# A change to a kernel

A Trainium2 kernel in Tile. Each change is traced through the code before it is run; then its result is given, and at the end why.

## The inputs

From the reference program:

~~~python
D_MODEL = 1024
BATCH = 1
SEQ = 512
DEPTH = 2
GRID_W = 64
CTX_LEN = 256
N_MIXERS = 3
Q_BLOCK = 128
ROPE_BASE = 10000.0
NORM_EPS = 1e-6
DIFF_DH = 64
DIFF_HEADS = D_MODEL // (2 * DIFF_DH)
GQA_DH = 128
GQA_HEADS = D_MODEL // GQA_DH
GQA_KV_HEADS = max(GQA_HEADS // 4, 1)
GQA_GROUP = GQA_HEADS // GQA_KV_HEADS
GLA_HEADS = 4
GLA_DK = D_MODEL // 2
GLA_DV = D_MODEL
GLA_DK_H = GLA_DK // GLA_HEADS
GLA_DV_H = GLA_DV // GLA_HEADS
GLA_GATE_RANK = 16
GLA_TAU = 16.0
GLA_CHUNK = 64
FFN_HIDDEN = ((8 * D_MODEL // 3 + 255) // 256) * 256
N_A = len(range(0, DEPTH, N_MIXERS))
N_B = len(range(1, DEPTH, N_MIXERS))
N_C = len(range(2, DEPTH, N_MIXERS))
kernel_name = 'hybrid_diff_gqa_gla_prefix_dit'
~~~

The reference program's inputs, by name, type and shape:

~~~text
x: float32 [1, 512, 1024]
c: float32 [1, 1024]
ctx: float32 [1, 256, 1024]
c_ctx: float32 [1024]
ada_w: float32 [2, 1024, 6144]
ada_b: float32 [2, 6144]
norm1_g: float32 [2, 1024]
norm2_g: float32 [2, 1024]
ffn_w_gu: float32 [2, 1024, 5632]
ffn_w_down: float32 [2, 2816, 1024]
diff_w_in: float32 [1, 1024, 3072]
diff_w_out: float32 [1, 1024, 1024]
diff_q_norm: float32 [1, 64]
diff_k_norm: float32 [1, 64]
diff_lambda_q1: float32 [1, 64]
diff_lambda_k1: float32 [1, 64]
diff_lambda_q2: float32 [1, 64]
diff_lambda_k2: float32 [1, 64]
diff_subln: float32 [1, 128]
gqa_w_in: float32 [1, 1024, 1536]
gqa_w_out: float32 [1, 1024, 1024]
gqa_q_norm: float32 [1, 128]
gqa_k_norm: float32 [1, 128]
gla_w_in: float32 [0, 1024, 3072]
gla_gate_w1_fwd: float32 [0, 1024, 16]
gla_gate_w2_fwd: float32 [0, 16, 512]
gla_gate_b_fwd: float32 [0, 512]
gla_gate_w1_bwd: float32 [0, 1024, 16]
gla_gate_w2_bwd: float32 [0, 16, 512]
gla_gate_b_bwd: float32 [0, 512]
gla_out_norm: float32 [0, 256]
gla_w_out: float32 [0, 1024, 1024]
~~~

## The kernel

This version passes the check below. Parts that the changes do not touch are left out, as marked.

~~~python
import math
from contextlib import ExitStack, nullcontext
import concourse.bass as bass
import concourse.tile as tile
from concourse import mybir
from concourse.masks import make_identity
from concourse._compat import with_exitstack
F32 = mybir.dt.float32
F32R = mybir.dt.float32r
I32 = mybir.dt.int32
AF = mybir.ActivationFunctionType
ALU = mybir.AluOpType
AX = mybir.AxisListType
PSUM = bass.MemoryType.PSUM
P = 128
D = 1024
KC = D // P
SEQ = 512
CTX = 256
T = SEQ + CTX
NLAT = SEQ // P
NTB = T // P
HID = 2816
NHC = HID // P
# ... lines 25 to 29 left out
DIFF_DH = 64
DIFF_HEADS = D // (2 * DIFF_DH)
GQA_DH = 128
GQA_HEADS = D // GQA_DH
GQA_KV = max(GQA_HEADS // 4, 1)
GQA_GROUP = GQA_HEADS // GQA_KV
# ... lines 36 to 44 left out
):
    nc = tc.nc
    V, S, G, PE = nc.vector, nc.scalar, nc.gpsimd, nc.tensor
    def dma(dst, src, pin=False):
        d = nc.sync.dma_start(dst, src)
        if pin:
            tc.keep_in_program_order(d)
    const = ctx.enter_context(tc.tile_pool(name="const", bufs=1))
    rawp = ctx.enter_context(tc.tile_pool(name="rawp", bufs=3))
    small = ctx.enter_context(tc.tile_pool(name="small", bufs=3))
    adap = ctx.enter_context(tc.tile_pool(name="adap", bufs=2))
    psum = {
        name: ctx.enter_context(tc.tile_pool(name=f"ps{name}", bufs=2, space=PSUM, reuse_waits="tile"))
        for name in "SPT"
    }
    def raw_tile(name, k, n):
        t = rawp.tile([P, 2048], F32, tag="raw", name=name)
        return t[:, : k * n].rearrange("p (k n) -> p k n", k=k)
    def ps2(name):
        return psum["S"].tile([P, 2, 512], F32, tag="psS", name=name)
    def psb(name, pool="P"):
        return psum[pool].tile([P, 512], F32, tag=f"ps{pool}", name=name)
    pools = {}
    def slab(tag, dt, name, k=1):
        pool, bufs = pools[tag]
        t = pool.tile([P, 2048], dt, tag=tag, name=name, bufs=bufs)
        return t if k == 1 else t.rearrange("p (k n) -> p k n", k=k)
# ... lines 72 to 83 left out
    def mm3(ps, lhi, llo, rhi, rlo, start, stop):
        PE.matmul(ps, lhi, rhi, start=start, stop=False)
        PE.matmul(ps, lhi, rlo, start=False, stop=False)
        PE.matmul(ps, llo, rhi, start=False, stop=stop)
# ... lines 88 to 90 left out
        V.scalar_tensor_tensor(r, m, 1.5, r, op0=ALU.add, op1=ALU.mult)
    def rstd_start(ss, n, width, name):
        m = small.tile([P, width], F32, tag=f"m{width}", name=f"m_{name}")
        r = small.tile([P, width], F32, tag=f"r{width}", name=f"r_{name}")
        V.tensor_scalar(m, ss, 1.0 / n, EPS, op0=ALU.mult, op1=ALU.add)
        S.activation(r, m, AF.Ln)
        S.activation(r, r, AF.Exp, scale=-0.5)
# ... lines 98 to 102 left out
    def x_src(tb):
        return x_in[0, tb * P : (tb + 1) * P, :] if tb < NLAT else ctx_in[0, (tb - NLAT) * P : (tb - NLAT + 1) * P, :]
    class Part:
        def __init__(self, tiles, c0=0, n=None):
            self.tiles, self.cols, self.per = tiles, slice(c0, None if n is None else c0 + n), KC // len(tiles)
        def k(self, k, cols=None):
            return self.tiles[k // self.per][:, k % self.per, cols or self.cols]
        def q(self, q):
            k0 = 4 * q % self.per
            return self.tiles[4 * q // self.per][:, k0 : k0 + 4, self.cols]
    class Act:
        def __init__(self, pfx, lat, cx=None):
            self.t = {}
            self.t[0] = [Part([slab(t, F32R, f"{pfx}lat{h}{q}", 4) for q, t in enumerate(ts)]) for h, ts in zip("hl", lat)]
            if cx:
                self.t[1] = [Part([slab(t, F32R, f"{pfx}ctx{h}", KC)]) for h, t in zip("hl", cx)]
# ... lines 119 to 128 stand in the diff
    ap_e = ape_es.enter_context(tc.tile_pool(name="ape", bufs=1, reuse_waits="tile"))
    ap_v = ape_es.enter_context(tc.tile_pool(name="apv", bufs=1, reuse_waits="tile"))
    es = ExitStack()
    npool = es.enter_context(tc.tile_pool(name="np0", bufs=2, reuse_waits="tile"))
    tb_order = [4, 5, 0, 1, 2, 3]
    xt0 = {tb: npool.tile([P, D], F32, tag="xt", name=f"xt{tb}") for tb in tb_order[:2]}
    R_C, R_CC, R_SUB = 0, 8, 16
    rows_c = npool.tile([P, P], F32, tag="rowsc", name="rows_c", bufs=1)
    dma(rows_c[0:8, :], c_in.rearrange("o (k p) -> (o k) p", p=P))
    dma(rows_c[8:16, :], cctx_in.rearrange("(k p) -> k p", p=P))
    dma(rows_c[16:17, :], subln)
    for tb in tb_order[:2]:
        dma(xt0[tb], x_src(tb))
# ... lines 142 to 151 left out
    ps = psb("ps_rowsc", "T")
# ... lines 153 to 155 left out
    cond = const.tile([P, KC, 32], F32, name="cond")
# ... lines 157 to 167 left out
    def gate_load(which):
        g = slab("gate", F32, f"gate0{which}", 2)
        for s in range(2):
            dma(g[:, s, :], grow0[which, s].partition_broadcast(P))
        gates[0, which] = g
    def ada_gate(j):
        ev = ada_mm(0, j, "P")
        row = adap.tile([P, 512], F32, tag="adaev", name=f"adarow0_{j}")
        dma(row[0:2, :], ada_b[0, j * 512 : j * 512 + 512].partition_broadcast(2))
        ps = psb(f"ps_adag0_{j}")
# ... lines 178 to 180 left out
    def ada_steps(l, j, cs, pool, tag, accs):
        accs += [pool.tile([P, 512], F32, tag=tag, name=f"adacc{l}_{j}_{s}") for s in cs]
        for half in range(2):
# ... lines 184 to 193 left out
    def ada_acc(*args):
        accs = []
        for _ in ada_steps(*args, accs):
            pass
        return accs
    def ada_cols(l, j, accs):
        n = len(accs)
        ps = psb(f"ps_adac{l}_{j}")
        for i in range(4):
            for x, acc in enumerate(accs):
                PE.matmul(ps[:, i * n + x : i * n + x + 1], acc[:, i * P : (i + 1) * P], ones_m[:, 0:1], start=True, stop=True)
        b0 = R_B + l * 48 + 4 * j
        V.scalar_tensor_tensor(
            mod[l][:, 4 * j : 4 * j + 4, :n], ps[:, : 4 * n].rearrange("p (i s) -> p i s", i=4), float(P),
            cols[:, b0 : b0 + 4].unsqueeze(2).to_broadcast([P, 4, n]), op0=ALU.mult, op1=ALU.add)
        if j in (3, 9):
            ada_scale(l, j // 6, ns=n)
    def ada_row(l, j, dst, acc):
        row = adap.tile([P, 512], F32, tag="adaev", name=f"adarow{l}_{j}")
        dma(row[0:1, :], ada_b[l : l + 1, j * 512 : j * 512 + 512])
        ps = psb(f"ps_adar{l}_{j}")
        PE.matmul(ps[0:1, :], ones_m[:, 0:1], acc, start=True, stop=True)
        V.scalar_tensor_tensor(row[0:1, :], ps[0:1, :], float(P), row[0:1, :], op0=ALU.mult, op1=ALU.add)
        dma(dst, row[0:1, :])
    def ada_mm(l, j, bank, wp=()):
        ps = psb(f"ps_ada{l}_{j}", bank)
        for half in range(2):
            if half in wp:
                w = npool.tile([P, 4, 512], F32, tag="aw", name=f"adaw{l}_{j}_{half}", bufs=4)
# ... lines 223 to 230 left out
        ev = adap.tile([P, 512], F32, tag="adaev", name=f"adaev{l}_{j}")
        (S.copy if bank == "P" else V.tensor_copy)(ev, ps)
        return ev
    def ada_chunk(l, j, ev=None, bank="P", wp=()):
        if ev is None:
            ev = ada_mm(l, j, bank, wp)
# ... lines 237 to 243 left out
    def ada_scale(l, which, k0=0, nk=KC, ns=2):
# ... lines 245 to 253 left out
        S.activation(xs, xt, AF.Square, accum_out=ss)
        r = rstd_act(ss, D, 1, f"n{nm}")
        V.tensor_scalar(xs, xt, r, None, op0=ALU.mult)
        return xs
    def norm_t(xs, tb, l, which, banks=None):
# ... lines 259 to 264 left out
                pt = psb(nm, "T") if q or l + which == 2 else ps2(nm)[:, 0, :]
# ... lines 266 to 269 left out
    last_v, last_s, last_m = [None], [None], [None]
    def norm_mod(xs, src, tb, l, which, nv=4):
# ... lines 272 to 284 left out
    def norm_m(xs, src, tb, l, which, hi, lo, nv=4):
# ... lines 286 to 290 left out
    def norm_b(xs, tb, l, which, hi, lo, banks=None):
        norm_m(xs, norm_t(xs, tb, l, which, banks), tb, l, which, hi, lo)
    class Forms:
        def __init__(self, l, halves, tiles):
            self.l, self.halves, self.tiles, self.ht, self.late = l, halves, tiles, {}, []
        def put(self, name, j, src, eng):
            if name not in self.tiles:
                self.late.append((name, j, src, eng))
                return
            t, cs = self.tiles[name], slice(j * P, j * P + P)
            S.copy(t[:, 0, :, cs], src)
            last_v[0] = eng.tensor_sub(t[:, 1, :, cs], src, t[:, 0, :, cs])
        def rest(self, tiles):
            self.tiles.update(tiles)
            for a in sorted(self.late, key=lambda a: a[0]):
                self.put(*a)
        def done(self, xs, tb, banks=None):
            ht = norm_mod(xs, norm_t(xs, tb, self.l, 1, banks), tb, self.l, 1)
            half = 0 if tb in self.halves[0] else 1
            j = self.halves[half].index(tb)
            lo, hi = ht[:, 0:4, :], ht[:, 4:8, :]
            self.ht[half, j] = (lo, hi)
            if half == 0:
                self.put("b11", j, lo, V)
                self.put("b21", j, hi, G)
            else:
                b11, b21 = self.ht[0, j]
                self.put("b22", j, hi, G)
                V.tensor_sub(b11, lo, b11)
                self.put("t1", j, b11, V)
                V.tensor_sub(lo, hi, lo)
                V.tensor_sub(hi, hi, b11)
                self.put("t2", j, hi, G)
                V.tensor_sub(b21, b21, hi)
                self.put("t3", j, lo, V)
                self.put("t4", j, b21, G)
# ... lines 327 to 334 left out
    def o_acc(wt, act, ch, tb, ks, nm):
        ah, al = act.blk(tb)
        ps = psb(f"pso{nm}{ch}{tb}")
# ... lines 338 to 341 left out
    def out_proj(wt, tags, xt, act, tbs, w_dram, g, nm, after, part):
        for ch in range(2):
            if (ch, 0) not in wt:
                o_weights(wt, tags, w_dram, nm, ch)
            for tb in tbs if ch else [t for t in tbs if t not in part] + list(part):
# ... lines 347 to 349 left out
                cs = slice(ch * 512, ch * 512 + 512)
                tmp = xtp.tile([P, 512], F32, tag="xtmp", name=f"xo{nm}{ch}{tb}")
# ... lines 352 to 359 left out
    def ffn(l, xt, act, tbs, g, tags, mid, before, extra, after):
# ... lines 361 to 364 left out
        def down(pi, acts, wd, tbs=tbs):
            for tb in tbs:
                s = 0 if tb < NLAT else 1
                ts_ = slice(tb * P, (tb + 1) * P)
                for ch in range(2):
                    cs = slice(ch * 512, ch * 512 + 512)
# ... lines 371 to 374 left out
                    tmp = xtp.tile([P, 512], F32, tag="xtmp", name=f"xd{l}_{pi}_{tb}_{ch}")
# ... lines 376 to 379 left out
        sil = None
# ... lines 381 to 393 left out
        def load(hc):
            if hc < NHC:
                w = wraw[hc] = raw_tile(f"gu{l}_{hc}", KC, 256)
                for u in range(2):
                    c0 = u * HID + hc * P
                    dma(w[:, :, u * P : u * P + P], w_gu[l, :, c0 : c0 + P].rearrange("(k p) n -> p k n", p=P))
                if hc % PIECE == 0:
                    wraw[hc, "d"] = raw_tile(f"wd{l}_{hc}", PIECE, D)
                    dma(wraw[hc, "d"], w_down[l, hc * P : (hc + PIECE) * P, :].rearrange("(k p) n -> p k n", p=P))
        st = {}
# ... lines 404 to 408 left out
            return whi, wlo, ps2(f"psgu{nm}"), psb(f"psgc{nm}", "T") if ncx else None
# ... lines 410 to 419 left out
        def early(hc, segs):
# ... lines 421 to 423 left out
            half = [[(0, slice(i, i + 256))] for i in range(0, SEQ, 256)]
# ... lines 425 to 434 left out
        for pi, piece in enumerate(pieces):
            for ci, hc in enumerate(piece):
# ... lines 437 to 453 left out
                if sil is None:
                    sil = slab(tags["sil"], F32, f"sil{l}", 2)
# ... lines 456 to 459 left out
                if ci == 0:
                    if tags["a"] is None:
                        aa = slab(tags["al"], F32R, f"a{l}_{pi}", 4)
                        acts = [[aa[:, x * 2 + c, :] for c in range(2)] for x in range(2)]
                    else:
                        acts = []
                        for x in "hl":
                            t = slab(tags["a"] if x == "h" else tags["al"], F32R, f"a{x}{l}_{pi}")
                            acts.append([t[:, c * width : c * width + width] for c in range(2)])
                    wd = [slab("w", F32R, f"d{x}{l}_{pi}", 2) for x in "hl"]
                S.copy(acts[0][ci], sl)
                if hc == NHC - 1 and l + 1 < DEPTH:
                    tc.keep_in_program_order(S.preload_act_table_set("natural_log_exp_and_others"))
                last_v[0] = V.tensor_sub(acts[1][ci], sl, acts[0][ci])
                with tc.issue_after(last_s[0].ins) if pi == 1 else nullcontext():
                    split(wd[0][:, ci, :], wd[1][:, ci, :], wr[:, ci, :])
                if pending is not None:
                    if before is not None:
                        before()
                        before = None
                    cut = len(tbs) - (2 if pi == len(pieces) - 1 else 0)
                    if ci == 0:
                        down(*pending, tbs[:cut])
                    elif cut < len(tbs):
                        down(*pending, tbs[cut:])
            pending = (pi, acts, wd)
        down(*pending)
# ... lines 487 to 498 stand in the diff
        def load(hc):
            if hc < NHC and hc not in raw:
                w = raw[hc] = raw_tile(f"gu{l}_{hc}", KC, 256)
                for u in range(2):
                    c0 = u * HID + hc * P
                    dma(w[:, :, u * P : u * P + P], w_gu[l, :, c0 : c0 + P].rearrange("(k p) n -> p k n", p=P))
        def prep(hc, n):
            w = raw[hc]
            r11, r12, r21, r22 = [w[:, k : k + 4, u : u + P] for u in (0, P) for k in (0, 4)]
            s1 = st_tile(hc)
            if n == 5:
                adds[0].tensor_add(s1, r21, r22)
                adds[1].tensor_sub(r21, r11, r21)
            elif n == 6:
                adds[2].tensor_sub(r11, s1, r11)
            elif n == 3:
                adds[3].tensor_sub(r12, r12, r11)
            src = {1: r11, 2: r12, 5: s1, 6: r11, 3: r12, 7: r21, 4: r22}[n]
            if not wq:
                t = slab("w", F32R, f"wf{l}_{hc}_{n}", 2).rearrange("p a (x k n) -> p a x k n", x=2, k=4)
                wq.extend([t[:, 0], t[:, 1]])
            t = wform[hc, n] = wq.pop(0)
            S.copy(t[:, 0], src)
            (G if n == 4 else V).tensor_sub(t[:, 1], src, t[:, 0])
            if n == 4:
                load(hc + 3)
        def put(hc, half, src):
            dma(a_dram[hc, :, half, :], src)
        preps = [e for e in order if e]
        nprep, puts = 0, []
        for hc in range(3):
            load(hc)
        for i, e in enumerate(order):
            if e is None:
                mid()
                continue
            hc, n = e
            while nprep <= min(i + PLEAD, len(preps) - 1):
                prep(*preps[nprep])
                nprep += 1
            while puts and puts[0][0] <= i - 2:
                put(*puts.pop(0)[1:])
# ... lines 541 to 547 stand in the diff
            w, x = wform.pop((hc, n)), F.tiles[RHS[n]]
            for k in range(4):
                for a_, b_ in ((0, 0), (0, 1), (1, 0)):
                    last_m[0] = PE.matmul(
# ... lines 552 to 558 stand in the diff
                V.tensor_add(g1, ps, c1)
                S.activation(g1, g1, AF.Silu)
            elif n == 5:
                S.copy(c5, ps)
            elif n == 6:
                S.copy(c2, ps)
            elif n == 3:
                V.tensor_add(g2, ps, c2)
                S.activation(g2, g2, AF.Silu)
            elif n == 7:
                V.tensor_add(u2, ps, c5)
                last_v[0] = V.tensor_mul(g2, g2, u2)
                puts.append((i, hc, 1, g2))
# ... lines 572 to 607 stand in the diff
                if b == "S":
                    t = ps2(f"psd{l}_{tb}")
                    ps[tb] = [t[:, 0, :], t[:, 1, :]]
                else:
                    ps[tb] = [psb(f"psd{l}_{tb}_{ch}", b) for ch in range(2)]
# ... lines 613 to 638 stand in the diff
        for kh in range(2):
            w = raw_tile(f"dw{h}_{kh}", 4, 384)
            for i in range(3):
                dma(
                    w[:, :, i * P : (i + 1) * P],
                    dw_in[0, kh * 512 : kh * 512 + 512, i * D + h * P : i * D + h * P + P].rearrange("(k p) n -> p k n", p=P))
            wtile[h, "raw", kh] = w
    def d_split(h, kq):
        w = wtile[h, "raw", kq // 2][:, 2 * (kq % 2) : 2 * (kq % 2) + 2, :]
        hi = apw.tile([P, 2, 384], F32R, tag="dwh", name=f"dwh{h}_{kq}", bufs=WBUF)
        lo = apw.tile([P, 2, 384], F32R, tag="dwl", name=f"dwl{h}_{kq}", bufs=WBUF)
        S.copy(hi, w)
        for k in range(2):
            (V if h == 1 or h == 0 and k == 0 else G).tensor_sub(lo[:, k, :], w[:, k, :], hi[:, k, :])
        wtile[h, kq] = (hi, lo)
    ctab = ap_e.tile([P, 2, NTB, DIFF_DH], F32, name="ctab")
    stab = ap_e.tile([P, 2, NLAT, DIFF_DH], F32, name="stab")
    g64 = npool.tile([P, 2, DIFF_DH], F32, tag="g64", name="g64", bufs=1)
    def load_rows():
        rows = npool.tile([P, P], F32, tag="rowsn", name="rows_n", bufs=1)
        dma(rows[0:16, :], norm1_g.rearrange("l (k p) -> (l k) p", p=P))
        dma(rows[16:32, :], norm2_g.rearrange("l (k p) -> (l k) p", p=P))
        dma(rows[32:128, :], ada_b.rearrange("l (k p) -> (l k) p", p=P))
        ps = psb("ps_rows", "T")
# ... lines 663 to 672 left out
        V.reduce_sum(lsum, lprod, axis=AX.X)
        S.activation(lsum, lsum, AF.Exp)
        V.tensor_sub(lam, lsum[:, 0:1], lsum[:, 1:2])
        V.tensor_scalar(lam, lam, LAMBDA_INIT, None, op0=ALU.add)
# ... lines 677 to 693 left out
    def prep(tb):
        xs = norm_a(npool.tile([P, D], F32, tag="xs", name=f"xs{tb}"), xt0[tb], tb, 0, 0)
        pt = norm_t(xs, tb, 0, 0)
        xk = xt0[tb].rearrange("p (q k n) -> p q k n", q=2, n=P)
        V.tensor_copy(xk[:, 0], pt[0])
        S.copy(xk[:, 1], pt[1])
    for tb in tb_order[:2]:
# ... lines 701 to 712 left out
    ev0 = ada_mm(0, 0, "T", (0, 1))
    load_rows()
    ada_chunk(0, 0, ev=ev0, bank="T")
# ... lines 716 to 720 left out
    for tb in tb_order[:2]:
# ... lines 722 to 725 left out
    for tb in tb_order[:2]:
# ... lines 727 to 729 left out
        for e, tb in enumerate(tbs_):
            xt0[tb] = x2[:, e, :]
    for tb in tb_order[2:]:
# ... lines 733 to 735 left out
    for tb in tb_order[2:]:
        hi, lo = h0.blk(tb)
        if tb % 2 == 0:
            xsl = npool.tile([P, 2, D], F32, tag="aw", name=f"xs{tb}", bufs=4)
        xs = xsl[:, tb % 2, :]
        norm_b(norm_a(xs, xt0[tb], tb, 0, 0), tb, 0, 0, hi, lo)
    es.close()
    dram = ctx.enter_context(tc.tile_pool(name="dram", bufs=1, space=bass.MemoryType.DRAM))
# ... lines 744 to 746 left out
    ap = es.enter_context(tc.tile_pool(name="ap", bufs=1, reuse_waits="tile"))
    gates = {}
    grow0 = dram.tile([2, 2, D], F32, name="grow0")
    grow = dram.tile([2, D], F32, name="grow")
# ... lines 751 to 754 left out
    def mk_ada1(j):
        acc = lambda: ada_acc(1, j, (0, 1) if j < 4 else (0,), adap, "adaev")
        if j // 2 % 3 == 2:
            dst = grow[j // 6 : j // 6 + 1, (j % 2) * 512 : (j % 2) * 512 + 512]
            return acc, lambda accs: ada_row(1, j, dst, accs[0])
        return acc, lambda accs: ada_cols(1, j, accs)
    NB = NTB
    ktile, qtile, vtile, dst, pst, ot = {}, {}, {}, {}, {}, {}
    def d_proj(h, bi):
        tb = tb_order[bi]
        ah, al = h0.blk(tb)
        ps = psb(f"psp{h}_{tb}", "P")
# ... lines 767 to 776 left out
    def d_norm(h, bi):
        tb = tb_order[bi]
        qk = dst[h, bi]
        t1 = ap_e.tile([P, 4, DIFF_DH], F32, tag="t1", name=f"t1_{h}_{tb}", bufs=3)
        ss = small.tile([P, 4], F32, tag="ss4", name=f"ss4_{h}_{tb}")
        S.activation(t1, qk, AF.Square)
        V.reduce_sum(ss, t1, axis=AX.X)
        m_, r = rstd_start(ss, DIFF_DH, 4, f"qk{h}_{tb}")
        dst[h, bi] = (qk, t1, m_, r)
    def d_rope(h, bi):
        tb = tb_order[bi]
        qk, t1, m_, r = dst[h, bi]
# ... lines 789 to 793 left out
        if tb < NLAT:
            t2 = ap_e.tile([P, 4, DIFF_DH], F32, tag="t2", name=f"t2_{h}_{tb}")
            v5 = lambda t: t.rearrange("p g (a h q) -> p g a h q", a=2, h=2)
            for i in range(2):
                gs = slice(2 * i, 2 * i + 2)
                st = stab[:, i, tb].rearrange("p (a h q) -> p a h q", a=2, h=2)
# ... lines 800 to 805 left out
    def d_dup(h, bi):
        tb = tb_order[bi]
        t1 = dst[h, bi]
# ... lines 809 to 815 left out
        tb = tb_order[bi]
        khl, qd = dst.pop((h, bi))
        pk = psb(f"pkq{h}_{tb}", "T")
# ... lines 819 to 831 left out
        tb = tb_order[bi]
# ... lines 833 to 836 left out
                ps = psum["S"].tile([P, 2, 512], F32, tag="psS", name=f"pS{h}_{tb}_{m_}")
# ... lines 838 to 843 left out
            ps = psum["S"].tile([P, 2, 512], F32, tag="psS", name=f"pS{h}_{tb}")
# ... lines 845 to 850 left out
        tb = tb_order[bi]
# ... lines 852 to 870 left out
                ap.tile([P, NTB, 2 * P], F32R, tag=f"aT{x}", name=f"aT{x}{h}_{bi}") for x in "hl"]
# ... lines 872 to 877 left out
        po = psb(f"po{h}_{bi}", "T")
# ... lines 879 to 892 left out
        pm = psum["S"].tile([P, 2, 512], F32, tag="psS", name=f"pm{h}")
# ... lines 894 to 900 left out
        S.activation(sq, mt, AF.Ln, scale=-2.0)
        S.activation(sq, sq, AF.Exp, scale=-0.5)
# ... lines 903 to 909 left out
        V.scalar_tensor_tensor(sq, mt, 1.5, sq, op0=ALU.add, op1=ALU.mult)
        V.scalar_tensor_tensor(o, o, sub_col, sq, op0=ALU.mult, op1=ALU.mult)
# ... lines 912 to 925 left out
    def transpose_probs(a, nk, hi, lo, nm, banks="TT"):
# ... lines 927 to 938 left out
    oT = None
    NSLOT = DIFF_HEADS * NB
    LEAD = NB + 1
    if True:
        for n in range(-LEAD, NSLOT + NB + 3):
# ... lines 944 to 972 left out
            if m < NSLOT:
                d_proj(hm, bm)
            if bi == 5 and 1 <= h <= DIFF_HEADS:
                o_mean(h - 1)
            if bm == 5 and hm + 1 < DIFF_HEADS and n < NSLOT:
                d_split(hm + 1, 3)
            if 0 <= m - 2 < NSLOT:
# ... lines 980 to 988 stand in the diff
    o_weights(wt, wtags, dw_out[0], "0", 0)
    for j in range(6, 10):
        ada0(j)
    for j in (4, 5, 10, 11):
        ada_gate(j)
    for h0_ in range(0, NSPILL, 2):
        w = raw_tile(f"ol{h0_}", 2, T)
        for h in (h0_, h0_ + 1):
            dma(w[:, h - h0_, :], o_spill[h])
        for h in (h0_, h0_ + 1):
            for s, sl in ((0, slice(0, SEQ)), (1, slice(SEQ, T))):
                hi, lo = oT.t[s]
# ... lines 1001 to 1014 stand in the diff
        t = slab("xc" if pr[0] == 4 else "x", F32, f"x{pr[0]}", 2)
# ... lines 1016 to 1022 stand in the diff
            if tb is not None:
                nq.append((tb, norm_a(xslot(tb), xt[tb], tb, l, which)))
# ... lines 1025 to 1030 stand in the diff
        def slot(tb):
            while tags and (ring or not free):
                t = slab(tags.pop(0), F32, f"xs{nm}_{len(tags)}", 2)
                free.extend([t[:, 0, :], t[:, 1, :]])
            free.append(free.pop(0))
            return free[-1] if ring else free.pop()
# ... lines 1037 to 1058 stand in the diff
    if True:
        def norm_rope(ps, nh, tb, i, nm, also=None):
            if not temps:
                t_ = raw_tile("gtemp", 1, 2048)[:, 0, :]
                temps.extend(t_[:, i * 512 : i * 512 + 512].rearrange("p (h d) -> p h d", h=4) for i in range(4))
            q, t1 = [t[:, :nh, :] for t in temps[:2]]
            temps[:] = temps[2:] + temps[:2]
            ss = small.tile([P, nh], F32, tag=f"gss{nh}", name=f"gss{nm}")
            S.copy(q, ps.rearrange("p (h d) -> p h d", h=nh))
            if also:
                split_psum(*also)
            S.activation(t1, q, AF.Square)
            V.reduce_sum(ss, t1, axis=AX.X)
            m_, r = rstd_start(ss, GQA_DH, nh, f"g{nm}")
            if tb < NLAT:
                t2 = xtp.tile([P, 512], F32, tag="xtmp", name=f"gu{nm}").rearrange("p (h d) -> p h d", h=4)[:, :nh, :]
                v5 = lambda t: t.rearrange("p g (a h q) -> p g a h q", a=2, h=2)
                st = gst[:, i, tb, :].rearrange("p (a h q) -> p a h q", a=2, h=2)
                for a in range(2):
                    for hf in range(2):
                        G.tensor_mul(
                            v5(t2)[:, :, a, hf, :], v5(q)[:, :, a, 1 - hf, :],
                            st[:, a, hf, :].unsqueeze(1).to_broadcast([P, nh, GQA_DH // 4]))
# ... lines 1082 to 1086 left out
            if tb < NLAT:
                for h in range(nh):
                    V.scalar_tensor_tensor(
                        t1[:, h, :], t2[:, h, :], r[:, h : h + 1], t1[:, h, :], op0=ALU.mult, op1=ALU.add)
            return t1
        def g_weights(c0, nm, tags):
            wt = []
            for kh in range(2):
                w = raw_tile(f"gw{nm}{kh}", 4, 512)
                dma(w, gw_in[0, kh * 512 : kh * 512 + 512, c0 : c0 + 512].rearrange("(k p) n -> p k n", p=P))
                hi, lo = [slab(tags[kh], F32R, f"gw{x}{nm}{kh}", 4) for x in "hl"]
                for k in range(4):
                    split(hi[:, k, :], lo[:, k, :], w[:, k, :])
                    wt.append((hi[:, k, :], lo[:, k, :]))
            return wt
        def g_proj(wt, tb, nm):
            ah, al = h1.blk(tb)
            ps = psb(f"psg{nm}{tb}", "P")
            for k in range(KC):
                hi, lo = wt[k]
                mm3(ps, ah.k(k), al.k(k), hi, lo, k == 0, k == KC - 1)
            return ps
        def tr(t_, nh, dsts, nm):
            pt = psb(f"pt{nm}", "T")
            for h in range(nh):
# ... lines 1112 to 1118 stand in the diff
        rt = rt[:, :1024].rearrange("p (c t d) -> p c t d", c=2, t=NLAT)
        dma(rt, rope128)
        for i, v in enumerate((gq_norm, gk_norm)):
            dma(g128[:, i, :], v[0].partition_broadcast(P))
        V.tensor_scalar(g128[:, 0, :], g128[:, 0, :], GQA_DH ** -0.5, None, op0=ALU.mult)
        for i in range(2):
            gb = g128[:, i, :].unsqueeze(1).to_broadcast([P, NLAT, GQA_DH])
            V.tensor_mul(gct[:, i], rt[:, 0], gb)
            for hf in range(2):
# ... lines 1128 to 1130 left out
                V.tensor_mul(
                    d_[:, :, :, hf, :], s_[:, :, :, hf, :],
                    g_[:, :, 1 - hf, :].unsqueeze(1).to_broadcast([P, NLAT, 2, GQA_DH // 4]))
        def g_step(pc, tb, pend):
                ps = g_proj(wt, tb, pc)
                if pend is not None:
                    tr(*pend)
                ts_ = slice(tb * P, (tb + 1) * P)
                if pc == "kv":
                    k_ = norm_rope(ps[:, :256], GQA_KV, tb, 1, f"k{tb}", (vv[0][:, tb, :], vv[1][:, tb, :], ps[:, 256:512]))
                    return (k_, GQA_KV, [t[:, :, ts_] for t in kT], f"k{tb}")
                else:
                    q_ = norm_rope(ps, 4, tb, 0, f"q{pc}{tb}")
                    return (q_, 4, [t[:, :, ts_] for t in qT[pc]], f"q{pc}{tb}")
# ... lines 1145 to 1151 stand in the diff
                    pend = g_step(pc, tb, pend)
    pbuf = []
# ... lines 1154 to 1160 stand in the diff
        gst_, pends = {}, []
        tr_at = {2: 0, 3: 1, 5: 2, 7: 3}
        for n in range(NU + LAG):
            h, tb = divmod(n, NLAT)
            if n in tr_at:
                tr(*pends[tr_at[n]])
            if n < NLAT:
                pends.append(g_step(1, n, pend if n == 0 else None))
            if n < NU:
                kv = h // GQA_GROUP
                ts_ = slice(tb * P, (tb + 1) * P)
                ps = psum["S"].tile([P, 2, 512], F32, tag="psS", name=f"pgS{h}_{tb}")
                for o, ks in ((ps[:, 0, :], slice(0, SEQ)), (ps[:, 1, :CTX], slice(SEQ, T))):
                    mm3(o, qT[h // 4][0][:, h % 4, ts_], qT[h // 4][1][:, h % 4, ts_], kT[0][:, kv, ks], kT[1][:, kv, ks], True, True)
                gst_[n] = [ps.rearrange("p a n -> p (a n)")[:, :T]]
            todo = []
# ... lines 1177 to 1183 stand in the diff
                p, l_ = softmax_exp([pbuf[n % 4]], gst_[n], T, f"g{n}")
            finish_lo(todo)
            if n < NU:
                rl = small.tile([P, 1], F32, tag="rl1", name=f"rlg{n}")
                V.reciprocal(rl, l_)
                G.tensor_scalar(p[0], p[0], rl, 0.0, op0=ALU.mult, op1=ALU.add)
                gst_[n] = p[0]
            if n - LAG >= 0 and tb2 % 2 == 1:
                kv = h2_ // GQA_GROUP
                po = psb(f"pgo{n}", "P")
                vs = slice(kv * P, kv * P + P)
                for kb in range(NTB):
                    mm3(po[:, :256], vv[0][:, kb, vs], vv[1][:, kb, vs], aT[0][:, kb, :], aT[1][:, kb, :], kb == 0, kb == NTB - 1)
                os_ = slice((tb2 - 1) * P, (tb2 + 1) * P)
                split_psum(oT1.t[0][0].k(h2_, os_), oT1.t[0][1].k(h2_, os_), po[:, :256])
            if n == NLAT + 2:
                g = slab("gate", F32, "gate1", 2)
# ... lines 1201 to 1226 stand in the diff
    row = np.repeat(np.arange(rows), GRID_W)
    col = np.tile(np.arange(GRID_W), rows)
    half = head_dim // 2
    inv = (ROPE_BASE ** (-np.arange(0, half, 2, dtype=np.float32) / np.float32(half))).astype(np.float32)
    ang = []
    for pos in (row, col):
        a = pos.astype(np.float32)[:, None] * inv[None, :]
# ... lines 1234 to 1237 left out
    return np.ascontiguousarray(tab.reshape(2, NLAT, P, head_dim).transpose(2, 0, 1, 3))
_INS = [
    "x", "c", "ctx", "c_ctx", "ada_w", "ada_b", "norm1_g", "norm2_g", "ffn_w_gu", "ffn_w_down",
# ... lines 1241 to 1243 left out
def kernel(**inputs):
# ... lines 1245 to 1250 left out
    vals += [("rope64", _rope_tables(DIFF_DH)), ("rope128", _rope_tables(GQA_DH))]
    for name, a in vals:
        arrays[f"in_{name}_dram"] = a
        args.append(nc.dram_tensor(f"in_{name}_dram", a.shape, mybir.dt.from_np(a.dtype), kind="ExternalInput").ap())
    args.append(nc.dram_tensor("out_0_dram", (1, SEQ, D), F32, kind="ExternalOutput").ap())
# ... lines 1256 to 1259 left out
~~~

## The check

Each version is built for the chip and then run in the instruction-level simulator with its race detector on. The run must end, and the outputs must be finite and agree with the reference within bounds. A version can fail by a data race, a semaphore race, a deadlock, NaN or inf, wrong values, a read of memory that it has not written, or a refusal by the build. The simulator fills memory that was never written with NaN and refuses most reads of bytes that still belong to an earlier tile. Tile gives a tile its slot at its first write; tiles of one tag take their slots in the order in which the code first writes them, while other ready work may be reordered; a deadlock over slots is found when the kernel is built.

## Change 1, to the kernel above

~~~diff
--- before.py
+++ after.py
@@ -119,10 +119,17 @@
         def blk(self, tb):
             s, o = (0, tb) if tb < NLAT else (1, tb - NLAT)
             return [Part(t.tiles, o * P, P) for t in self.t[s]]
-    h0p = ctx.enter_context(tc.tile_pool(name="h0p", bufs=1, side="right", reuse_waits="tile"))
-    for t_ in "cde":
-        pools[t_] = (h0p, 2)
-    h0 = Act("h0", ("dd", "ee"), "cc")
+    h0_es = ExitStack()
+    h0p = h0_es.enter_context(tc.tile_pool(name="h0p", bufs=2, side="right", reuse_waits="tile"))
+    class Act0(Act):
+        def __init__(self, pfx):
+            self.t = {0: [], 1: []}
+            for x in "hl":
+                t = h0p.tile([P, KC * T], F32R, tag="h", name=f"{pfx}{x}")
+                lat_ = t[:, : KC * SEQ].rearrange("p (k n) -> p k n", k=KC)
+                self.t[0].append(Part([lat_[:, :4], lat_[:, 4:]]))
+                self.t[1].append(Part([t[:, KC * SEQ :].rearrange("p (k n) -> p k n", k=KC)]))
+    h0 = Act0("h0")
     apw_es = ExitStack()
     apw = apw_es.enter_context(tc.tile_pool(name="apw", bufs=1, side="right", reuse_waits="tile"))
     ape_es = ExitStack()
@@ -487,12 +494,12 @@
     RHS = {1: "b11", 2: "b21", 3: "b22", 4: "t4", 5: "t1", 6: "t2", 7: "t3"}
     PLEAD = 7
     def product_order():
-        o = [(0, 1), (0, 2), (1, 1), (1, 2), None, (2, 1), (2, 2), (0, 5), (0, 6), (0, 3), (0, 7), (1, 5), (0, 4), (1, 6), (1, 3), (1, 7)]
+        o = [(0, 1), None, (0, 2), (1, 1), (1, 2), None, (2, 1), (2, 2), (0, 5), (0, 6), (0, 3), (0, 7), (1, 5), (0, 4), (1, 6), (1, 3), (1, 7)]
         o += [(1, 4), (2, 5), (2, 6), (2, 3), (2, 7)]
         for h in range(3, NHC):
             o += [(h, 1), (h - 1, 4), (h, 2), (h, 5), (h, 6), (h, 3), (h, 7)]
         return o + [(NHC - 1, 4)]
-    def ffn_up(l, F, ev_tile, st_tile, a_dram, adds, mid):
+    def ffn_up(l, F, ev_tile, st_tile, a_dram, adds, mid, step):
         th = len(F.halves[0]) * P
         order = product_order()
         raw, wq, wform, ev, psA, psC = {}, [], {}, {}, {}, {}
@@ -541,7 +548,6 @@
             if n == 1:
                 t = [psb(f"psu{l}_{hc}{x}") for x in "ab"] if hc == 2 else ps2(f"psu{l}_{hc}")
                 psA[hc] = t if hc == 2 else [t[:, 0, :], t[:, 1, :]]
-                ev[hc] = ev_tile(hc)
             if n == 5:
                 psC[hc] = psb(f"psc{l}_{hc}", "T")
             ps = {2: lambda: psA[hc][1], 3: lambda: psC[hc], 5: lambda: psC[hc]}.get(n, lambda: psA[hc][0])()[:, :th]
@@ -552,7 +558,9 @@
                         ps, w[:, a_, k, :], x[:, b_, k, :],
                         start=(n in (1, 2, 5) and k == 0 and a_ + b_ == 0),
                         stop=(k == 3 and a_ == 1), skip_group_check=n in (3, 4, 6, 7))
-            c1, c2, c5, g1, g2, u2 = [ev[hc][:, e * th : e * th + th] for e in range(6)]
+            for e_ in {1: (0,), 2: (3,), 5: (2,), 6: (1,), 3: (4,), 7: (5,), 4: ()}[n]:
+                ev[hc, e_] = ev_tile(hc, e_)
+            c1, c2, c5, g1, g2, u2 = [ev.get((hc, e_)) for e_ in range(6)]
             if n == 1:
                 S.copy(c1, ps)
             elif n == 2:
@@ -572,36 +580,49 @@
             else:
                 last_v[0] = V.tensor_mul(g1, g1, ps)
                 puts.append((i, hc, 0, g1))
+            step(i)
         for a in puts:
             put(*a[1:])
         if l + 1 < DEPTH:
             tc.keep_in_program_order(S.preload_act_table_set("natural_log_exp_and_others"))
-    def ffn_down(l, xt, halves, g, a_dram, a_tile, banks, lo_eng, step, after):
+    def ffn_down(l, xt, halves, g, a_dram, a_tile, banks, lo_eng, after):
         th = len(halves[0]) * P
+        seq = [(half, k) for half in range(2) for k in range(NHC)]
+        raws, aw, ww = {}, {}, {}
+        def load(i):
+            if i >= len(seq):
+                return
+            half, k = seq[i]
+            if k % 4 == 0:
+                n = min(4, NHC - k)
+                r = raws["a", half, k] = raw_tile(f"ar{l}_{half}_{k}", 4, th)[:, :n]
+                dma(r, a_dram[k : k + n, :, half, :].rearrange("k p n -> p k n"))
+            if k % 2 == 0:
+                r = raws["w", half, k] = raw_tile(f"wd{l}_{half}_{k}", 2, D)
+                dma(r, w_down[l, k * P : (k + 2) * P, :].rearrange("(k p) n -> p k n", p=P))
+        def prep(i):
+            if i >= len(seq):
+                return
+            half, k = seq[i]
+            if k % 4 == 0:
+                r = raws.pop(("a", half, k))
+                n = r.shape[1]
+                t = a_tile(half * ((NHC + 3) // 4) + k // 4).rearrange("p (x k n) -> p x k n", x=2, k=4)
+                S.copy(t[:, 0, :n], r)
+                V.tensor_sub(t[:, 1, :n], r, t[:, 0, :n])
+                for e in range(n):
+                    aw[half, k + e] = (t[:, 0, e], t[:, 1, e])
+            r = raws["w", half, k - k % 2][:, k % 2]
+            t = slab("w", F32R, f"wd{l}_{half}_{k}x", 2)
+            S.copy(t[:, 0], r)
+            lo_eng.tensor_sub(t[:, 1], r, t[:, 0])
+            ww[half, k] = (t[:, 0], t[:, 1])
+        PREP, LOAD, TAIL = 3, 5, 2
+        for i in range(LOAD):
+            load(i)
+        for i in range(PREP):
+            prep(i)
         for half, tbs in enumerate(halves):
-            items, aw, ww = [], {}, {}
-            def prep(k):
-                if k >= NHC:
-                    return
-                if k % 4 == 0:
-                    n = min(4, NHC - k)
-                    r = raw_tile(f"ar{l}_{half}_{k}", 4, th)[:, :n]
-                    dma(r, a_dram[k : k + n, :, half, :].rearrange("k p n -> p k n"))
-                    t = a_tile(half, k).rearrange("p (x k n) -> p x k n", x=2, k=4)
-                    S.copy(t[:, 0, :n], r)
-                    V.tensor_sub(t[:, 1, :n], r, t[:, 0, :n])
-                    for e in range(n):
-                        aw[k + e] = (t[:, 0, e], t[:, 1, e])
-                if k % 2 == 0:
-                    r = raw_tile(f"wd{l}_{half}_{k}", 2, D)
-                    dma(r, w_down[l, k * P : (k + 2) * P, :].rearrange("(k p) n -> p k n", p=P))
-                    ww["raw"] = r
-                t = slab("w", F32R, f"wd{l}_{half}_{k}x", 2)
-                S.copy(t[:, 0], ww["raw"][:, k % 2])
-                lo_eng.tensor_sub(t[:, 1], ww["raw"][:, k % 2], t[:, 0])
-                ww[k] = (t[:, 0], t[:, 1])
-            for k in range(3):
-                prep(k)
             ps = {}
             for j, tb in enumerate(tbs):
                 b = banks[half][j]
@@ -613,26 +634,28 @@
             def mms(k, tb, ch):
                 j = tbs.index(tb)
                 ts_, cs = slice(j * P, j * P + P), slice(ch * 512, ch * 512 + 512)
-                mm3(ps[tb][ch], aw[k][0][:, ts_], aw[k][1][:, ts_], ww[k][0][:, cs], ww[k][1][:, cs], k == 0, k == NHC - 1)
-            def out(tb, ch):
-                s = 0 if tb < NLAT else 1
-                cs = slice(ch * 512, ch * 512 + 512)
-                tmp = xtp.tile([P, 512], F32, tag="xtmp", name=f"xd{l}_{tb}_{ch}")
-                V.tensor_mul(tmp, ps[tb][ch], gates[g][:, s, cs])
-                last_v[0] = V.tensor_add(xt[tb][:, cs], xt[tb][:, cs], tmp)
-                after(tb, ch)
-            TAIL = 2
+                a, w = aw[half, k], ww[half, k]
+                mm3(ps[tb][ch], a[0][:, ts_], a[1][:, ts_], w[0][:, cs], w[1][:, cs], k == 0, k == NHC - 1)
             for k in range(NHC - TAIL):
-                prep(k + 3)
+                load(half * NHC + k + LOAD)
                 for tb in tbs:
                     for ch in range(2):
                         mms(k, tb, ch)
-                step(half, k)
+                prep(half * NHC + k + PREP)
+            for k in range(NHC - TAIL, NHC):
+                load(half * NHC + k + LOAD)
+            prep(half * NHC + NHC - TAIL + PREP)
             for tb in tbs:
                 for ch in range(2):
                     for k in range(NHC - TAIL, NHC):
                         mms(k, tb, ch)
-                    out(tb, ch)
+                    s = 0 if tb < NLAT else 1
+                    cs = slice(ch * 512, ch * 512 + 512)
+                    tmp = xtp.tile([P, 512], F32, tag="xtmp", name=f"xd{l}_{tb}_{ch}")
+                    V.tensor_mul(tmp, ps[tb][ch], gates[g][:, s, cs])
+                    last_v[0] = V.tensor_add(xt[tb][:, cs], xt[tb][:, cs], tmp)
+                    after(tb, ch)
+            prep(half * NHC + NHC - 1 + PREP)
     wtile = {}
     WBUF = 7
     def d_load(h):
@@ -980,9 +1003,12 @@
                 d_tr(*divmod(m - 2, NB))
             if m == NSLOT - 1:
                 apw_es.close()
-                oT = Act("oT0", ("dd", "ee"), "cc")
-    s2 = ctx.enter_context(tc.tile_pool(name="s2", bufs=1, side="right", reuse_waits="tile"))
-    pools.update(w=(s2, 4), f=(s2, 1))
+                oT = Act0("oT0")
+    s2_es = ExitStack()
+    s2 = s2_es.enter_context(tc.tile_pool(name="s2", bufs=1, side="right", reuse_waits="tile"))
+    pools.update(w=(s2, 4))
+    def half_slab(name, dt=F32):
+        return s2.tile([P, 1024], dt, tag="fa", name=name, bufs=2)
     es.close()
     ape_es.close()
     wt, wtags = {}, ("ww", "ww")
@@ -1001,14 +1027,18 @@
                 split(hi.k(h), lo.k(h), w[:, h - h0_, sl])
     NPAC = 4
     part = {}
-    pac = slab("f", F32, "pac", 4)
+    pac = [half_slab(f"pac{i}").rearrange("p (k n) -> p k n", k=2) for i in range(NPAC // 2)]
     for i, tb in enumerate(tb_order[:NPAC]):
         ps = o_acc(wt, oT, 0, tb, range(NSPILL), "0p")
-        part[tb] = pac[:, i, :]
+        part[tb] = pac[i // 2][:, i % 2, :]
         S.copy(part[tb], ps)
     xtp = ctx.enter_context(tc.tile_pool(name="xtp", bufs=2, reuse_waits="tile"))
     s3 = ctx.enter_context(tc.tile_pool(name="s3", bufs=1, reuse_waits="tile"))
-    pools.update(gate=(s3, 1), x=(s3, 2), l=(s3, 4), k=(s3, 2), xc=(s3, 1), g=(s3, 2))
+    pools.update(gate=(s3, 1), x=(s3, 2), xc=(s3, 1))
+    up_es, m_es = ExitStack(), ExitStack()
+    bfp = up_es.enter_context(tc.tile_pool(name="bfp", bufs=1, reuse_waits="tile"))
+    eva = up_es.enter_context(tc.tile_pool(name="eva", bufs=2, reuse_waits="tile"))
+    mp = m_es.enter_context(tc.tile_pool(name="mp", bufs=4, reuse_waits="tile"))
     gate_load(0)
     xt = {}
     for pr in ((4, 5), (0, 1), (2, 3)):
@@ -1016,7 +1046,6 @@
         for e, tb in enumerate(pr):
             xt[tb] = t[:, e, :]
             dma(xt[tb], x_src(tb))
-    h2 = Act("h2", ("ll", "ll"), "kk")
     def mk_after(l, which, xslot, finish, lag, hold=None):
         nq = []
         def after(tb, flush=False):
@@ -1025,6 +1054,8 @@
             while len(nq) > (0 if flush else lag) and (flush or tb != hold):
                 b, xs = nq.pop(0)
                 finish(xs, b)
+                if flush == 1 and flush is not True:
+                    break
         return after
     def slots(tags, nm, ring=False):
         free = []
@@ -1037,22 +1068,82 @@
         return slot
     def finish_to(l, which, act):
         return lambda xs, tb: norm_b(xs, tb, l, which, *act.blk(tb))
-    after = mk_after(0, 1, slots(["g", "f"], "01", True), finish_to(0, 1, h2), 1, NLAT - 1)
+    HALVES = ([4, 5, 0], [1, 2, 3])
+    TH = 3 * P
+    form_view = lambda t: t.rearrange("p (x k n) -> p x k n", x=2, k=4)
+    F0 = Forms(0, HALVES, {
+        n: form_view(bfp.tile([P, 8 * TH], F32R, tag=n, name=f"hf0{n}", bufs=1)) for n in ("b11", "b21", "b22")})
+    after = mk_after(0, 1, lambda tb: mp.tile([P, D], F32, tag="m", name=f"xs01{tb}") if tb not in (2, 3) else half_slab(f"xs01{tb}"), lambda xs, tb: F0.done(xs, tb, "T" if tb in (2, 3) else None), 1, NLAT - 1)
     out_proj(wt, wtags, xt, oT, tb_order, dw_out[0], gates[0, 0], "0", after, part)
+    tt = [h0p.tile([P, KC * T], F32R, tag="h", name=f"tf{i}") for i in range(2)]
+    F0.rest({n: form_view(tt[i // 2][:, i % 2 * 8 * TH : i % 2 * 8 * TH + 8 * TH]) for i, n in enumerate(("t1", "t2", "t3", "t4"))})
     lat = list(range(NLAT))
-    h1 = []
-    def after0(tb, ch):
-        if ch == 0:
+    def ada_work(js):
+        for j in js:
+            cs = (0, 1) if j < 4 else (0,)
+            accs = [adap.tile([P, 512], F32, tag="adaev", name=f"adacc1_{j}_{s}") for s in cs]
+            for k0 in range(0, KC, 2):
+                w = half_slab(f"adw{j}_{k0}").rearrange("p (k n) -> p k n", k=2)
+                dma(w, ada_w[1, k0 * P : (k0 + 2) * P, j * 512 : j * 512 + 512].rearrange("(k p) n -> p k n", p=P))
+                yield
+                with tc.issue_after(last_v[0].ins):
+                    for k in range(2):
+                        for s, acc in zip(cs, accs):
+                            c = cond[:, k0 + k, s : s + 1]
+                            if k0 + k == 0:
+                                V.tensor_scalar(acc, w[:, k, :], c, None, op0=ALU.mult)
+                            else:
+                                V.scalar_tensor_tensor(acc, w[:, k, :], c, acc, op0=ALU.mult, op1=ALU.add)
+            yield
+            with tc.issue_after(last_m[0].ins):
+                if j // 2 % 3 == 2:
+                    ada_row(1, j, grow[j // 6 : j // 6 + 1, (j % 2) * 512 : (j % 2) * 512 + 512], accs[0])
+                else:
+                    ada_cols(1, j, accs)
+    ada_it = ada_work((0, 1, 2, 3, 6, 7, 8, 9, 4, 5, 10, 11))
+    ada_n = [0]
+    def ada_step(i):
+        while ada_n[0] < (i - 14) // 2:
+            ada_n[0] += 1
+            next(ada_it, None)
+    a0 = dram.tile([NHC, P, 2, TH], F32, name="a0")
+    def mid0():
+        after(None, 1)
+        if not evb:
+            evb.append(None)
             return
-        if not h1:
-            h1.append(Act("h1", ("ll", "ll"), "kk"))
-            h1.append(mk_after(1, 0, slots(["w", "f"], "10", True), finish_to(1, 0, h1[0]), 1))
-        h1[1](tb)
-    tags0 = dict(gu="cd", a="g", al="e", sil="f")
-    ffn(0, xt, h2, tb_order, (0, 1), tags0, lambda: after(None, True), lambda: gate_load(1), [mk_ada1(j) for j in (0, 1, 2, 3, 6, 7, 8, 9, 4, 5, 10, 11)], after0)
-    h1[1](None, True)
-    h1 = h1[0]
-    kT = [slab("e", F32R, f"kT{x}")[:, : GQA_KV * T].rearrange("p (k n) -> p k n", k=GQA_KV) for x in "hl"]
+        evb.clear()
+        m_es.close()
+        gate_load(1)
+        evb.append(up_es.enter_context(tc.tile_pool(name="evb", bufs=2, reuse_waits="tile")))
+    evb = []
+    st0 = eva.tile([P, 2, 4, P], F32, tag="st", name="st0", bufs=1)
+    def ev0(hc, e):
+        n = ("c1", "c2", "c5", "g1", "g2", "u2")[e]
+        return (eva if e in (0, 3) else evb[0]).tile([P, TH], F32, tag=n, name=f"{n}0_{hc}", bufs=3 if n == "g1" else 2)
+    ffn_up(
+        0, F0, ev0, lambda hc: st0[:, hc % 2], a0, (G, G, G, G), mid0, ada_step)
+    for _ in ada_it:
+        pass
+    up_es.close()
+    a2t = h0p.tile([P, KC * T], F32R, tag="h", name="a2t")
+    s3b = ctx.enter_context(tc.tile_pool(name="s3b", bufs=1, reuse_waits="tile"))
+    pools.update(l=(s3b, 4), k=(s3b, 2), g=(s3b, 2))
+    h1 = Act("h1", ("ll", "ll"), "kk")
+    after = mk_after(
+        1, 0, slots(["g", "g"], "10", True),
+        lambda xs, tb: norm_b(xs, tb, 1, 0, *h1.blk(tb), banks="P" if tb in HALVES[0] else None), 1)
+    ffn_down(
+        0, xt, HALVES, (0, 1), a0, lambda i: a2t[:, i % 2 * 8 * TH : i % 2 * 8 * TH + 8 * TH],
+        (("S", "S", "P"), ("T", "S", "S")), G, lambda tb, ch: after(tb) if ch else None)
+    after(None, True)
+    s2_es.close()
+    h0_es.close()
+    cde = ctx.enter_context(tc.tile_pool(name="cde", bufs=1, side="right", reuse_waits="tile"))
+    pools.update({t_: (cde, 2) for t_ in "cde"})
+    s2b = ctx.enter_context(tc.tile_pool(name="s2b", bufs=1, side="right", reuse_waits="tile"))
+    pools.update(w=(s2b, 4), f=(s2b, 1))
+    kT = [slab("c", F32R, f"kT{x}")[:, : GQA_KV * T].rearrange("p (k n) -> p k n", k=GQA_KV) for x in "hl"]
     vv = [slab("g", F32R, f"vv{x}")[:, : GQA_KV * T].rearrange("p (t n) -> p t n", t=NTB) for x in "hl"]
     qT = {}
     temps = []
@@ -1112,7 +1203,7 @@
                 PE.transpose(pt[:, h * P : (h + 1) * P], t_[:, h, :], ident)
             split_psum(dsts[0], dsts[1], pt[:, : nh * P].rearrange("p (h n) -> p h n", n=P))
         pend = None
-        wt = g_weights(GQA_HEADS * GQA_DH, "kv", "cd")
+        wt = g_weights(GQA_HEADS * GQA_DH, "kv", "ed")
         gct, gst = [t.rearrange("p (i t d) -> p i t d", i=2, t=NLAT) for t in (lambda t: (t[:, :1024], t[:, 1024:]))(slab("gate", F32, "gtab"))]
         rt = raw_tile("rope128", 1, 2048)[:, 0, :]
         g128 = rt[:, 1024:1280].rearrange("p (i d) -> p i d", i=2)
@@ -1145,7 +1236,7 @@
         for tb in tb_order:
             pend = g_step("kv", tb, pend)
         for pc in range(2):
-            wt = g_weights(512 * pc, pc, ("ww", "cd")[pc])
+            wt = g_weights(512 * pc, pc, ("ww", "ed")[pc])
             qT[pc] = [slab("kw"[pc], F32R, f"qT{pc}{x}", 4) for x in "hl"]
             if pc == 0:
                 for tb in lat:
@@ -1154,7 +1245,7 @@
     for t_ in ("f", "xc"):
         pbuf += [t[:, :T] for t in (lambda t: (t[:, 0, :], t[:, 1, :]))(slab(t_, F32, f"p_{t_}", 2))]
     oT1 = Act("oT1", ("ll", "ll"))
-    wto, wtags = {}, ("dk", "wc")
+    wto, wtags = {}, ("dk", "we")
     LAG = 2
     NU = GQA_HEADS * NLAT
     if True:
@@ -1177,7 +1268,7 @@
             if n - LAG >= 0:
                 h2_, tb2 = divmod(n - LAG, NLAT)
                 if tb2 % 2 == 0:
-                    aT = [slab(t_, F32R, f"gaT{t_}{n}")[:, : NTB * 2 * P].rearrange("p (k n) -> p k n", k=NTB) for t_ in ("ww", "cc")[(n - LAG) // 2 % 2]]
+                    aT = [slab(t_, F32R, f"gaT{t_}{n}")[:, : NTB * 2 * P].rearrange("p (k n) -> p k n", k=NTB) for t_ in ("ww", "ee")[(n - LAG) // 2 % 2]]
                 qs = slice((tb2 % 2) * P, (tb2 % 2) * P + P)
                 todo = transpose_probs(gst_.pop(n - LAG), NTB, aT[0][:, :, qs], aT[1][:, :, qs], f"g{n}", "TT" if n % 2 else "TP")
             if n < NU:
@@ -1201,26 +1292,16 @@
                 for i in range(2):
                     dma(g[:, i, :], grow[i].partition_broadcast(P))
                     gates[1, i] = g[:, i : i + 1, :]
-    HALVES1 = ([0, 1], [2, 3])
-    TH1 = 2 * P
-    form1 = lambda n, t: slab(t, F32R, f"hf1{n}", 2).rearrange("p x (k n) -> p x k n", k=4)
-    F1 = Forms(1, HALVES1, {n: form1(n, t) for n, t in (("b11", "e"), ("b21", "e"), ("b22", "g"), ("t1", "g"), ("t2", "d"), ("t3", "d"), ("t4", "k"))})
-    after = mk_after(
-        1, 1, slots(["xc", "f"], "11"), lambda xs, tb: F1.done(xs, tb), 1, NLAT - 1)
+    h3 = Act("h3", ("dd", "cc"))
+    after = mk_after(1, 1, slots(["f", "xc"], "11", True), finish_to(1, 1, h3), 1, NLAT - 1)
     out_proj(wto, wtags, xt, oT1, lat, gw_out[0], gates[1, 0], "1", after, {})
-    st1 = slab("k", F32, "st1").rearrange("p (s k n) -> p s k n", s=4, k=4)
-    a1 = dram.tile([NHC, P, 2, TH1], F32, name="a1")
-    ffn_up(
-        1, F1, lambda hc: slab("l", F32, f"ev1_{hc}"), lambda hc: st1[:, hc % 4], a1, (G, G, V, V),
-        lambda: after(None, True))
+    tags1 = dict(gu="gk", a=None, al="l", sil="l")
     def store(tb, ch):
         last = tb == NLAT - 1
         if ch or last:
             cs = slice(ch * 512 if last else 0, ch * 512 + 512)
             dma(out[0, tb * P : (tb + 1) * P, cs], xt[tb][:, cs])
-    ffn_down(
-        1, xt, HALVES1, (1, 1), a1, lambda half, k: slab("l", F32R, f"a21_{half}_{k}"),
-        (("S", "S"), ("P", "T")), G, lambda half, k: None, store)
+    ffn(1, xt, h3, lat, (1, 1), tags1, lambda: after(None, True), None, [], store)
 def _rope_tables(head_dim):
     import numpy as np
     rows = SEQ // GRID_W
~~~

### Trace

1. The diff, hunk by hunk.
 - h0 leaves tags c, d, e for pool `h0p`, tag "h", bufs 2, tiles [P, 6144] F32R. `Act0` builds the Part views.
 - `product_order` gains a second None. `ffn_up` takes `step` and makes one ev tile per e.
 - `ffn_down` is rewritten with `load`, `prep`, PREP 3, LOAD 5, TAIL 2.
 - oT moves to `Act0`. s2 holds w x4 and fa x2.
 - pac becomes two half slabs. s3 loses l, k, g. New pools are bfp, eva, mp, evb, s3b, cde, s2b.
 - Layer 0 FFN becomes Forms plus up/down, with `ada_work` interleaved. Layer 1 FFN becomes `ffn` with tags1. Attention swaps tags c and e.

2. Views. h0: 8*512 + 8*256 = 6144 columns. Lat is one Part with two tiles of 4 k, so `per` is 4 and `k(5)` reads `tiles[1][:, 1]`. Ctx has one Part with per 8. The indices match the old layout. oT0 needs both "h" slots; it is created at m == NSLOT-1, after the last `d_proj` read of h0.

3. Space, in KiB. Old after s3: rawp 24, adap 4, xtp 4, s3 96, right side 48+40 = 216 plus const and small. New with mp open: rawp 24, adap 4, xtp 4, s3 32, bfp 3*12288 B = 36, eva 4096+3072+4608 = 11776 B = 11.5, mp 16, right 88. That is 215.5 plus the same const and small, 512 bytes under what already builds. evb is 4 tags*2*1536 = 12288 B in place of mp's 16384 B. Later: s3b 64, cde 48, s2b 40 give 216 again. It fits.

4. Do pools close as a stack? Left: xtp, s3, bfp, eva, mp. `m_es.close()` pops the top, evb goes there, and `up_es.close()` pops evb, eva, bfp before s3b opens. Right: `s2_es` closes before `h0_es`. Both orders nest.

5. The norm queue, lag 1, hold 3. In ch 1: after(4) pops none, after(5) pops 4, after(0) pops 5, after(1) pops 0, after(2) pops 1, after(3) is held. nq = [2, 3]. `after(None, 1)` passes an int, so `flush is not True` breaks after one. First None finishes 2, second finishes 3. mp then has no later user, since xs for 4, 5, 0, 1 are last read in done(3) or before it.

6. Forms before `rest`. done(1) puts b22 and defers t1..t4. Is a deferred source overwritten? b11 feeds t1 and is not written after; hi, lo and b21 are each final at their put. The tt tiles wait for oT, whose readers in `out_proj` are already written down. Each of t1..t4 is 3072 columns, two per tile. First matmul on t1 is (0, 5) at i = 8, after the mid at i = 5.

7. fa slots, 2. pac0 and pac1 are read in ch 0; xs01_2 and xs01_3 are written in ch 1; adw tiles begin at i = 16, after done(3). No cyclic need. A chunk is 2*512 = 1024 columns, the exact slab.

8. ev tiles. i=0 makes c1_0, i=2 g1_0, i=3 c1_1, i=4 g1_1: all from eva, so `evb[0]` is not touched while it is None. i=8 makes c5_0 from the open pool. g1_3 at i=24 reuses g1_0, finished at 13 and put at 15. g1_4 at 31 reuses g1_1, put at 19. g1_5 at 38 reuses g1_2, put at 25. g2 and u2, two each, turn over faster. `ev.get` yields None only for names that branch does not use.

9. PSUM in the up phase. psA 0 and 1 hold both S slots; done(2) and done(3) ask for "T", and psC first needs T at i=8. psA 2 takes both P slots from i=6 to (2,4) at i=23. The first `ada_cols` is the sixth `next`: (i-14)//2 = 6, so i = 26. P is free by then. S returns after (0,4) at 13, before psA 3 at 22.

10. The extra None moves prep one further ahead. At product index p, i = p+2 and forms up to p+9 are written down, ten against eight places in w. Is that a deadlock? The copy for the late slab waits for the slab of earlier products, whose forms and matmuls do not depend on that copy. The old order already overran by one (p+8). Other ready work may pass it, and raw reloads come at n == 4 in the same prep order. No circle.

11. `ada_work`. adaev has 2 slots: j < 4 takes two accs and no row; gate j takes one acc and one row. The next j's accs are first written after the previous cols or row. Twelve j need 61 calls, all made before `up_es.close()`. j = 3 and 9 still trigger `ada_scale` after columns 2 and 8. Operands are SBUF with a [P, 1] scalar, legal for VectorE. The edges point at earlier instructions.

12. `ffn_down` raw tiles: a0, w0, w2, a4, w4 with 3 slots. Consumption is at prep 0, 1, 3, 4, 5, the same order, so DMAs four and five wait only. Middle: mms(17), prep(20) into half 1 of a2t, last read at k=15. End of half 0: mms(19), prep(22) into half 0, last read k=19; prep(23) takes w of 19; w holds 20..23 during the tail; prep(24) follows it. Next half starts with prep(25). Loads reach 43. Chunk k=20 has n=2 and fills only k 20, 21. Each a view is 3072 of 6144.

13. Banks there. Half 0 is S, S, P. after(5) finishes 4 with banks "P", both held by tb 0's sums. The transposes wait for slots; tb 0's tail mms and its V reads need none of their output, so they run on. In half 1, norm of 0 uses P; norm of 1 comes after psd for 1 and 2 is read, so T and one S are free. How `norm_t` reads `banks` lies in lines left out.

14. Layer 1. kT in c; weights "ed" finish at n=3, gaT "ee" first at n=4. h3 takes d and c after ch 0 weights and kT are done; ch 1 weights use w and e. xs slots: f and xc give four. `aa` and `sil` share l, four slots, once oT1 is read. gu "gk" follows vv and the wto k slabs. `store(tb, ch)` matches the callback form.

15. Weighing. No order, slot or value fault is found. The riskiest places are the P transposes behind tb 0's accumulators, closed by the `V.tensor_mul(tmp, ps[tb][ch], ...)` that frees them, and the a2t rewrite, closed by `prep` standing after `mms`. Residual doubt sits in the unseen `banks` handling and the slot scheduler. The forecast is a pass.

Verdict before the run: it passes the check (chance of passing: 77 in 100).

### Result

The version passed the check. It also gave the right result on a Trainium2 chip.

## Why change 1 passed

A near version deadlocked:

~~~text
DeadlockException: Deadlock detected!
Tile pt0120_6749 (needed by I-6750, InstMatmult from kernel.py::275) is waiting for a slot of tag 'psS' of pool 'psS' (bufs=2); all of that tag's slots are held by psu0_0_6679, psu0_1_6715.
Tile adw0_0_7049 (needed by I-7050, InstDMACopy from kernel.py::49) is waiting for a slot of tag 'fa' of pool 's2' (bufs=2); all of that tag's slots are held by xs012_6558, xs013_6622.
Tile gu0_4_6884 (needed by I-6885, InstDMACopy from kernel.py::49) is waiting for a slot of tag 'raw' of pool 'rawp' (bufs=3); all of that tag's slots are held by gu0_1_6649, gu0_2_6652, gu0_3_6823.
[cut]
~~~

From that version to this one (the hunks that bear on the fault; 4 others are left out):

~~~diff
--- before.py
+++ after.py
@@ -495,10 +495,10 @@
     PLEAD = 7
     def product_order():
-        o = [(0, 1), (0, 2), (1, 1), (1, 2), None, (2, 1), (2, 2), (0, 5), (0, 6), (0, 3), (0, 7), (1, 5), (0, 4), (1, 6), (1, 3), (1, 7)]
+        o = [(0, 1), None, (0, 2), (1, 1), (1, 2), None, (2, 1), (2, 2), (0, 5), (0, 6), (0, 3), (0, 7), (1, 5), (0, 4), (1, 6), (1, 3), (1, 7)]
         o += [(1, 4), (2, 5), (2, 6), (2, 3), (2, 7)]
         for h in range(3, NHC):
             o += [(h, 1), (h - 1, 4), (h, 2), (h, 5), (h, 6), (h, 3), (h, 7)]
         return o + [(NHC - 1, 4)]
-    def ffn_up(l, F, ev_tile, st_tile, a_dram, adds, mid, step, own):
+    def ffn_up(l, F, ev_tile, st_tile, a_dram, adds, mid, step):
         th = len(F.halves[0]) * P
         order = product_order()
@@ -1058,4 +1055,6 @@
                 b, xs = nq.pop(0)
                 finish(xs, b)
+                if flush == 1 and flush is not True:
+                    break
         return after
     def slots(tags, nm, ring=False):
@@ -1075,5 +1074,5 @@
     F0 = Forms(0, HALVES, {
         n: form_view(bfp.tile([P, 8 * TH], F32R, tag=n, name=f"hf0{n}", bufs=1)) for n in ("b11", "b21", "b22")})
-    after = mk_after(0, 1, lambda tb: mp.tile([P, D], F32, tag="m", name=f"xs01{tb}") if tb in HALVES[0] else half_slab(f"xs01{tb}"), lambda xs, tb: F0.done(xs, tb), 1, NLAT - 1)
+    after = mk_after(0, 1, lambda tb: mp.tile([P, D], F32, tag="m", name=f"xs01{tb}") if tb not in (2, 3) else half_slab(f"xs01{tb}"), lambda xs, tb: F0.done(xs, tb, "T" if tb in (2, 3) else None), 1, NLAT - 1)
     out_proj(wt, wtags, xt, oT, tb_order, dw_out[0], gates[0, 0], "0", after, part)
     tt = [h0p.tile([P, KC * T], F32R, tag="h", name=f"tf{i}") for i in range(2)]
@@ -1110,5 +1109,9 @@
     a0 = dram.tile([NHC, P, 2, TH], F32, name="a0")
     def mid0():
-        after(None, True)
+        after(None, 1)
+        if not evb:
+            evb.append(None)
+            return
+        evb.clear()
         m_es.close()
         gate_load(1)
~~~

Each `ps2` tile takes one of two psS slots. `ps2(f"psu{l}_{hc}")` for hc 0 and 1 fills both, and `psA[0][0]` stays open until product (0, 4), which reads t4. t4 is complete only after done(2) and done(3).

In the near version one flush came after (0, 1), (0, 2), (1, 1), (1, 2), and its norm passed no bank. The default `psb(nm, "T") if q or l + which == 2 else ps2(nm)[:, 0, :]` then takes psS for q = 0. The message shows exactly this: pt0120 waits for psS, held by psu0_0 and psu0_1. The transpose waits for sums that wait for the forms it feeds. The message's xs012 and xs013 hold both fa slots because those norms never finish, so adw0_0 waits behind them. The wait of gu0_4 is likely downstream too.

Here `"T" if tb in (2, 3) else None` sends both late norms away from psS, and psC first takes T at i = 8, after the second None. Splitting the flush alone would not cure it: at i = 5 both psu tiles hold psS (not run).

The rule, from code and message: a tile written while an accumulator holds a bank must not need that accumulator's slot if the accumulator's end depends on it.

The trace in hindsight. The forecast was right. Step 9 decided it: both S slots held, done(2) and done(3) on T, psC at i = 8. One detail of step 9 is false: psA 2 does not hold both P slots until i = 23. Its tile b serves only (2, 2), is read by `V.tensor_add(g1, ps, c1)` at i = 7 and is free after that; only tile a is held until (2, 4). The slip overstates the pressure and does not change the forecast. Recounted and correct: 215.5 KiB, ten forms against eight places, `ada_cols` at the sixth `next` and i = 26, 61 calls. Step 15 ranks the P transposes and a2t as riskiest and leaves out the psS cycle that the near run shows, although step 9 had closed it. Steps 9 and 13 rest on left-out lines for how `norm_t` uses `banks`; step 10 rests on the check's statement that other ready work may be reordered past a waiting copy. The pass settles these doubts for the build, and the chip run gave the right result.

To carry over. When transposes are interleaved with open accumulation groups, list the holders of the requested tile's own PSUM tag at that point and, if they fill all its slots, check that for at least one holder neither its last matmul nor its last read depends on the tile being requested.
